# A change to a kernel

A Trainium2 kernel in Tile for eight cores. Each change is traced through the code before it is run; then its result is given, and at the end why.

## The inputs

From the reference program:

~~~python
D_MODEL = 2048
BATCH = 1
SEQ = 512
DEPTH = 1
CHUNK = 64
Q_BLOCK = 128
N_MIXERS = 3
N_HEADS = 4
HEAD_DIM = 256
ATTN_WIDTH = N_HEADS * HEAD_DIM
DIFF_QK_DIM = HEAD_DIM // 2
D_FF = -(-8 * D_MODEL // (3 * 256)) * 256
RMS_EPS = 1e-6
DIFF_EPS = 1e-5
ALIBI_MAX_EXP = 8.0
HI = lax.Precision.HIGHEST
kernel_name = "chunk_causal_hybrid_fox_stickbreak_diffattn"
_drawn_inputs = setup_float32
def setup_float32(seed: int = 0) -> dict:
    key = jax.random.key(0)
    keys = jax.random.split(key, 20)
    D, H, A = D_MODEL, N_HEADS, ATTN_WIDTH
    n_fox = len(range(0, DEPTH, N_MIXERS))
    n_sb = len(range(1, DEPTH, N_MIXERS))
    n_diff = len(range(2, DEPTH, N_MIXERS))
    def nrm(i, shape, scale):
        return jax.random.normal(keys[i], shape, jnp.float32) * scale
    return {
        "x": nrm(0, (BATCH, SEQ, D), 1.0),
        "norm_mix": 1.0 + nrm(1, (DEPTH, D), 0.02),
        "fox_w_in": nrm(2, (n_fox, D, 3 * A + H), D ** -0.5),
        "fox_b_f": 2.0 + nrm(3, (n_fox, H), 0.5),
        "fox_w_out": nrm(4, (n_fox, A, D), A ** -0.5),
        "sb_w_in": nrm(5, (n_sb, D, 3 * A), D ** -0.5),
        "sb_w_out": nrm(6, (n_sb, A, D), A ** -0.5),
        "diff_w_in": nrm(7, (n_diff, D, 3 * A), D ** -0.5),
        "diff_lambda_q1": nrm(8, (n_diff, DIFF_QK_DIM), 0.1),
        "diff_lambda_k1": nrm(9, (n_diff, DIFF_QK_DIM), 0.1),
        "diff_lambda_q2": nrm(10, (n_diff, DIFF_QK_DIM), 0.1),
        "diff_lambda_k2": nrm(11, (n_diff, DIFF_QK_DIM), 0.1),
        "diff_subln": 1.0 + nrm(12, (n_diff, HEAD_DIM), 0.02),
        "diff_w_out": nrm(13, (n_diff, A, D), A ** -0.5),
        "norm_ffn": 1.0 + nrm(14, (DEPTH, D), 0.02),
        "ffn_w_gate_up": nrm(15, (DEPTH, D, 2 * D_FF), D ** -0.5),
        "ffn_w_down": nrm(16, (DEPTH, D_FF, D), D_FF ** -0.5),
        "final_norm": 1.0 + nrm(17, (D,), 0.02),
    }
def setup_float32(seed=0):
    import zlib
    import numpy as np
    out = dict(_drawn_inputs(seed))
    spreads = {}
    factors = {'norm_mix': 4.331, 'norm_ffn': 4.0, 'final_norm': 2.822}
    for name, (base, spread) in spreads.items():
        noise = np.random.default_rng([zlib.crc32(name.encode()), seed]).standard_normal(out[name].shape)
        drawn = base * np.exp(spread * noise) if base else spread * noise
        out[name] = __import__('jax').numpy.asarray(drawn.astype(out[name].dtype))
    for name, factor in factors.items():
        out[name] = (out[name] * factor).astype(out[name].dtype)
    return out
def setup_inputs():
    return {k: jnp.asarray(v).astype(jnp.bfloat16) for k, v in setup_float32(0).items()}
~~~

## The kernel

This version passes the check below.

~~~python
from concourse import bass, mybir
from concourse.replica_groups import get_hbm_peer
BF = mybir.dt.bfloat16
F32 = mybir.dt.float32
F32R = mybir.dt.float32r
I32 = mybir.dt.int32
ACTF = mybir.ActivationFunctionType
ALU = mybir.AluOpType
AX = mybir.AxisListType
ET = mybir.EngineType
POOL = ET.Pool
C8 = ("core_a", "core_b", "hbm")
RG = [list(range(8))]
D, S, A, DFF = 2048, 512, 1024, 5632
FS = DFF // 8
NB, BR = 2, 256
P = 128
NEG = -1.0e30
def input_shard_spec():
    return {
        "x": (None, None, C8),
        "norm_mix": (None, C8),
        "fox_w_out": (None, None, C8),
        "ffn_w_down": (None, None, C8),
        "norm_ffn": (None, C8),
        "final_norm": (C8,),
    }
def kernel(tc, ins, outs):
    nc = tc.nc
    out = outs[0]
    SYNC = mybir.DependencyInfo(mybir.DependencyClass.Sync, mybir.DependencyReason.DATA)
    NOSYNC = mybir.DependencyInfo(mybir.DependencyClass.NoSync, mybir.DependencyReason.DATA)
    with (
        tc.sbuf_pool(name="sb", bufs=1) as sb,
        tc.sbuf_pool(name="wk", bufs=2) as wk,
        tc.psum_pool(name="pm", bufs=2) as pm,
        tc.psum_pool(name="pa", bufs=2) as pa,
        tc.psum_pool(name="pg", bufs=4) as pg,
    ):
        def T(shape, dt, name):
            return sb.tile(shape, dt, name=name)
        def bank(dt=F32, pool=pm, tag="mm", name="ps"):
            return pool.tile([P, 2048 // mybir.dt.size(dt)], dt, name=name, tag=tag)
        def after(inst, *deps):
            for d in deps:
                tc.add_manual_dep(inst.ins, d.ins.name, SYNC, reason="order")
        first = {}
        def mm(o, lhsT, rhs, owner, stop=False):
            f = first.get(id(owner))
            i = nc.tensor.matmul(o, lhsT=lhsT, rhs=rhs, start=f is None, stop=stop, skip_group_check=True)
            first.setdefault(id(owner), (i, owner))
            return i
        def rsqrt(v, n, name):
            h = T([P, n], F32, name + "h")
            u = T([P, n], F32, name + "u")
            nc.vector.tensor_scalar(u[:], v, 1.0 / D, 1e-6, ALU.mult, ALU.add)
            y = T([P, n], F32, name + "y")
            yi = y[:].bitcast(I32)
            nc.vector.tensor_scalar(yi, u[:].bitcast(I32), 1, None, ALU.logical_shift_right)
            nc.vector.tensor_scalar(h[:], u[:], -0.5, None, ALU.mult)
            nc.vector.tensor_scalar(yi, yi, -1.0, float(0x5F3759DF), ALU.mult, ALU.add)
            t = T([P, n], F32, name + "t")
            for _ in range(2):
                if n == 1:
                    nc.vector.scalar_tensor_tensor(out=t[:], in0=y[:], scalar=h[:], in1=y[:], op0=ALU.mult, op1=ALU.mult)
                else:
                    nc.vector.tensor_tensor(out=t[:], in0=y[:], in1=y[:], op=ALU.mult)
                    nc.vector.tensor_tensor(out=t[:], in0=t[:], in1=h[:], op=ALU.mult)
                nc.vector.scalar_tensor_tensor(out=y[:], in0=t[:], scalar=1.5, in1=y[:], op0=ALU.add, op1=ALU.mult)
            return y
        pidv = nc.vector.partition_id()
        par = pidv % 2
        npar = (pidv + 1) % 2
        hd = pidv // 2
        pid = nc.sync.partition_id()
        xs = T([P, 4, 256], BF, "xs")
        xv = ins["x"][0].rearrange("(t p) c -> p t c", p=P)
        gmT = T([P, 2], BF, "gmT")
        gfb = T([P, 2], BF, "gfb")
        bfb = T([P, 4], BF, "bfb")
        nc.scalar.dma_start(out=xs[:, 0:2, :], in_=xv[:, 0:2, :])
        nc.scalar.dma_start(out=gmT[:], in_=ins["norm_mix"][0].rearrange("(k c) -> c k", c=P))
        nc.scalar.dma_start(out=xs[:, 2:4, :], in_=xv[:, 2:4, :])
        nc.scalar.dma_start(out=bfb[:], in_=ins["fox_b_f"][0:1, :].broadcast_to([P, 4]))
        warm = T([P, 512], BF, "warm")
        nc.vector.memset(warm[:], 0.0)
        identb = T([P, P], BF, "identb")
        nc.gpsimd.memset(identb[:], 0.0)
        nc.gpsimd.affine_select(out=identb[:], in_=identb[:], compare_op=ALU.not_equal, fill=1.0, base=0, pattern=[[-1, P]], channel_multiplier=1)
        identr = T([P, P], F32R, "identr")
        nc.vector.tensor_copy(identr[:], identb[:])
        ident16 = T([P, P], F32R, "ident16")
        nc.vector.tensor_scalar(ident16[:], identb[:], -16.0, None, ALU.mult)
        maskl = T([P, 3 * P], BF, "maskl")
        nc.gpsimd.memset(maskl[:], 0.0)
        nc.gpsimd.affine_select(out=maskl[:], in_=maskl[:], compare_op=ALU.is_ge, fill=NEG, base=P, pattern=[[-1, 3 * P]], channel_multiplier=1)
        maskn = maskl[:, P:2 * P]
        onesb = T([P, 1], BF, "onesb")
        nc.vector.memset(onesb[:], 1.0)
        wm = [T([P, 8, 256], BF, "wm0")]
        wm1 = [T([P, 4, 256], BF, f"wm1{r}") for r in range(2)]
        wv = [T([P, 8, P], BF, f"wv{a}") for a in range(2)]
        wf = T([P, 2, 4], BF, "wf")
        wout = T([P, 8, 256], BF, "wout")
        gfin = T([P, 256], BF, "gfin")
        wga = [T([P, 8, 256], BF, f"wga{a}") for a in range(2)]
        wx = [T([P, 8, 768], BF, f"wx{a}") for a in range(2)]
        wub = [T([P, 8, 384], BF, f"wub{a}") for a in range(2)]
        wd = [w[:] for w in (wga[0], wga[1], wout, wm[0])]
        wd5 = wv[0][:].rearrange("p r c -> p (r c)").rearrange("p (j c) -> p j c", j=4)
        def wdown(t, r):
            return wd5[:, r] if t == 5 else wm1[r // 4][:, r % 4] if t == 4 else wd[t][:, r]
        xTs = [[T([P, BR], BF, f"xTs{b}{a}") for a in range(2)] for b in range(NB)]
        xT = [[T([P, 8, BR], BF, f"xT{b}{a}") for a in range(2)] for b in range(NB)]
        s1_s = T([P, 4, 5], F32, "s1_s")
        s1 = T([P, 8, 20], F32, "s1")
        QK = [T([P, 2, 2, BR], F32R, f"QK{b}") for b in range(NB)]
        V = T([P, 4, P], BF, "V")
        Qs = T([P, 2, P], F32R, "Qs")
        VP = T([P, 4, P], BF, "VP")
        OTs = [T([P, BR], BF, f"OTs{b}") for b in range(NB)]
        OT = [T([P, 8, BR], BF, f"OT{b}") for b in range(NB)]
        hs = [[T([P, BR], BF, f"hs{b}{a}") for a in range(2)] for b in range(NB)]
        hT = [T([P, 2, 8, S], BF, "hT")]
        hT = hT[0]
        st_s = [T([P, 2], F32, f"sts{b}") for b in range(NB)]
        st = [T([P, 8, 2], F32, f"st{b}") for b in range(NB)]
        acg = [T([P, 8, S], BF, f"acg{t}") for t in range(5)]
        acp = T([P, BR], BF, "acp")
        ac5 = T([P, 8, BR], BF, "ac5")
        fs_s = [T([P, 1 + i // 3], F32, f"fss{i}") for i in range(4)]
        fs = [T([P, 8, 1 + i // 3], F32, f"fs{i}") for i in range(4)]
        o_g = [xT[i // 2][i % 2][:].rearrange("p a b -> p (a b)").rearrange("p (r c) -> p r c", r=8) for i in range(4)]
        flat = lambda x: [y for z in x for y in (flat(z) if isinstance(z, list) else [z])]
        shared = flat([xT, s1, QK, VP, OT, hT, st, acg, acp, ac5, fs])
        win = ins["fox_w_in"][0].rearrange("(r a p) c -> a p r c", a=2, p=P)
        wgu_v = ins["ffn_w_gate_up"][0].rearrange("(r a p) c -> a p r c", a=2, p=P)
        wd_v = ins["ffn_w_down"][0].rearrange("(r q) c -> q r c", q=FS)
        moff = (pid % 2) * A + (pid // 2) * 256
        def load(o, i, *deps):
            d = nc.sync.dma_start(out=o, in_=i)
            after(d, *deps)
            return d
        with (
            tc.collective(replica_groups=RG, shared_outs=[t[:] for t in shared], sems=40) as cc,
            tc.manual_schedule(),
        ):
            semi = iter(cc.sems)
            lslot, lsrc = next(semi), []
            def gather(dst, src, pat="R p f -> S p R f", group=None, local=False):
                if group is not None:
                    if not group:
                        group.update(sem=next(semi), n=0, dst=[])
                    group["n"] += cc.remote_dma_broadcast_einops(dst, src, remote_sem=group["sem"], repeat=pat)
                    group["dst"].append(dst)
                    return
                sem = next(semi)
                lsem = lslot if local else None
                n = cc.remote_dma_broadcast_einops(dst, src, remote_sem=sem, repeat=pat, local_sem=lsem)
                if local:
                    lsrc.append(src)
                    if len(lsrc) == 4:
                        cc.wait_inc(lsem, 4 * nc.gpsimd.remote_dma_broadcast_local_sem_inc, acquire_for_writing=lsrc)
                cc.wait_inc(sem, n, acquire=[dst])
            def arrive(group):
                cc.wait_inc(group["sem"], group["n"], acquire=group["dst"])
            load(wm[0][:], win[0, :, :, bass.ds(moff, 256)])
            load(wf[:], ins["fox_w_in"][0].rearrange("(r a p) c -> r p a c", a=2, p=P)[bass.ds(pid, 1), :, :, 3 * A:3 * A + 4].rearrange("r p a c -> (r p) a c"))
            pw = bank(name="pw", pool=pg, tag="gu")
            def keep_warm(n, w=512):
                for _ in range(n):
                    nc.tensor.matmul(pw[:, 0:w], lhsT=warm[:, 0:P], rhs=warm[:, 0:w], start=True, stop=True)
            nc.scalar.preload_act_table_set("natural_log_exp_and_others")
            epsb = T([P, 1], F32, "epsb")
            nc.vector.memset(epsb[:], 1e-6)
            ssa = T([P, 2], F32, "ssa")
            gmf = T([P, 2], F32, "gmf")
            nc.vector.tensor_copy(gmf[:], gmT[:])
            ev = [[None] * 2 for _ in range(NB)]
            pxs = [None] * NB
            s1_group = {}
            for b in range(NB):
                px = pxs[b] = [bank(BF, name="px", pool=(pa, pm)[b], tag=("at", "mm")[b]) for _ in range(2)]
                for a in range(2):
                    for i in range(2):
                        nc.tensor.transpose(px[a][:, P * i:P * i + P], xs[:, 2 * b + i, P * a:P * a + P], identb[:])
                keep_warm(4 - 2 * b, 128)
                for a in range(2):
                    ev[b][a] = nc.vector.tensor_scalar(xTs[b][a][:], px[a][:, 0:BR], gmf[:, a:a + 1], None, ALU.mult)
                    if b == 0 and a == 0:
                        for i in range(2):
                            gather(xT[0][0][:, :, P * i:P * i + P], xTs[0][0][:, P * i:P * i + P])
                    elif b == 0:
                        gather(xT[0][a][:], xTs[0][a][:], group=s1_group)
            xsT = [[None, T([P, BR], BF, "xsT01")], [T([P, BR], BF, f"xsT1{a}") for a in range(2)]]
            jk = wk.tile([P, 256], BF, name="jk", tag="jk")
            jv = wk.tile([P, 256], BF, name="jv", tag="jk")
            for i in range(2):
                nc.scalar.activation(out=jk[:], in_=xs[:, i, :], func=ACTF.Square, accum_out=ssa[:, i:i + 1])
                nc.vector.tensor_tensor_reduce(out=jv[:], in0=xs[:, 2 + i, :], in1=xs[:, 2 + i, :], scale=1.0, scalar=0.0, op0=ALU.mult, op1=ALU.add, accum_out=s1_s[:, 2 + i, 4:5])
            nc.vector.tensor_copy(s1_s[:, 0:2, 4], ssa[:])
            for b, a in ((0, 1), (1, 0), (1, 1)):
                nc.scalar.copy(xsT[b][a][:], pxs[b][a][:, 0:BR])
            keep_warm(2)
            keep_warm(1, 128)
            pf = bank(name="pf", pool=pa, tag="at")
            for i in range(4):
                for a in range(2):
                    mm(pf[:, 4 * i:4 * i + 4], xTs[i // 2][a][:, P * (i % 2):P * (i % 2) + P], wf[:, a, :], pf, a == 1)
            sev = nc.vector.tensor_copy(s1_s[:, :, 0:4], pf[:, 0:16].rearrange("p (i c) -> p i c", i=4))
            gather(s1[:], s1_s[:].rearrange("p i c -> p (i c)"), group=s1_group)
            arrive(s1_group)
            for rh in range(2):
                load(wm1[rh][:], win[1, :, 4 * rh:4 * rh + 4, bass.ds(moff, 256)], *([] if rh else [sev]))
            rb = T([P, S], F32, "rb")
            pq = [None, None]
            qev = [None, None]
            def qk_part(b, a, hf, ks=range(8), c=slice(0, BR)):
                if pq[b] is None:
                    pq[b] = [bank(name="pq", pool=pg, tag="gu") for _ in range(2)]
                for k in ks:
                    w = wm[0][:, k] if a == 0 else wm1[k // 4][:, k % 4]
                    mm(pq[b][hf][:, c], w[:, P * hf:P * hf + P], xT[b][a][:, k, c], pq[b][hf], a == 1 and k == 7)
            def qk_half(b, a):
                for hf in range(2):
                    qk_part(b, a, hf)
            def qk_send(b):
                for hf in range(2):
                    qev[b] = nc.vector.tensor_tensor(out=QK[b][:, bass.ds(par, 1), hf, :], in0=pq[b][hf][:, 0:BR].unsqueeze(1), in1=rb[:, BR * b:BR * b + BR].unsqueeze(1), op=ALU.mult)
                sem = next(semi)
                for arm in tc.SwitchCoreId(engines=[POOL], n=128):
                    peer = get_hbm_peer(arm.pa)
                    s = arm.logical % 2
                    cc.remote_dma(QK[b][:, s], QK[b][:, s], remote_sem=sem, pid=peer.peer_pid, routing_id=peer.peer_routing_id, dma_engine_mask=peer.peer_dma_mask)
                cc.wait_inc(sem, 16, acquire=[QK[b][:]])
            pvs = [None, None]
            def v_part(b, a, i):
                if a == 0 and i == 0:
                    pvs[b] = [bank(name="pv") for _ in range(2)]
                for k in range(8):
                    mm(pvs[b][i][:, 0:P], xT[b][a][:, k, P * i:P * i + P], wv[a][:, k, :], pvs[b][i], a == 1 and k == 7)
            def v_half(b, a):
                for i in range(2):
                    v_part(b, a, i)
            def v_rows(b, i):
                o, p, r = V[:, 2 * b + i, :], pvs[b][i][:, 0:P], r1f[:, 2 * b + i:2 * b + i + 1]
                return nc.scalar.activation(out=o, in_=p, func=ACTF.Copy, scale=r)
            def bcast(cols, n, ident=identr):
                pb = bank(name="pb", pool=pa, tag="at")
                for i in range(n):
                    nc.tensor.matmul(pb[:, P * i:P * i + P], lhsT=cols[:, i:i + 1].broadcast_to([P, P]), rhs=ident[:], start=True, stop=True, skip_group_check=True)
                return pb
            for i in range(2):
                for hf in range(2):
                    qk_part(0, 0, hf, c=slice(P * i, P * i + P))
            sr = T([P, 4, 5], F32, "sr")
            sri = nc.vector.tensor_reduce(out=sr[:].rearrange("p i c -> p (i c)"), in_=s1[:].rearrange("p r i -> p i r"), axis=AX.X, op=ALU.add)
            gather(xT[1][0][:], xTs[1][0][:], local=True)
            after(cc.last_trigger, sri)
            for rh in range(2):
                load(wv[0][:, 4 * rh:4 * rh + 4], win[0, :, 4 * rh:4 * rh + 4, bass.ds(2 * A + pid * P, P)], *([] if rh else [sri]))
            r1 = T([P, 4], F32R, "r1")
            lnv = T([P, 4], F32, "lnv")
            nc.scalar.activation(out=lnv[:], in_=sr[:, :, 4], func=ACTF.Ln, bias=epsb[:], scale=1.0 / D)
            nc.scalar.activation(out=r1[:], in_=lnv[:], func=ACTF.Exp, scale=-0.5)
            r1f = r1[:].bitcast(F32)
            pb = bcast(r1, 4)
            bff = T([P, 4], F32, "bff")
            nc.vector.tensor_copy(bff[:], bfb[:])
            bfo = T([P, 1], F32, "bfo")
            nc.vector.tensor_copy(bfo[:], bff[:, bass.ds(hd, 1)])
            z = T([P, 4], F32, "z")
            nc.vector.tensor_tensor(out=z[:].unsqueeze(2), in0=sr[:, :, bass.ds(hd, 1)], in1=r1[:].unsqueeze(2), op=ALU.mult)
            nc.vector.tensor_scalar(z[:], z[:], bfo[:], None, ALU.add)
            na = T([P, 4], F32, "na")
            nc.vector.scalar_tensor_tensor(out=na[:], in0=z[:], scalar=-1.0, in1=z[:], op0=ALU.mult, op1=ALU.min)
            nc.scalar.activation(out=na[:], in_=na[:], func=ACTF.Exp)
            nc.scalar.activation(out=na[:], in_=na[:], func=ACTF.Ln, bias=1.0)
            nc.scalar.preload_act_table_set("exp_and_others")
            nc.vector.tensor_copy(rb[:], pb[:])
            ls = T([P, 4], F32R, "ls")
            nc.vector.scalar_tensor_tensor(out=ls[:], in0=z[:], scalar=0.0, in1=na[:], op0=ALU.min, op1=ALU.subtract)
            Y3 = T([P, S], F32, "Y3")
            Yx = T([P, 3 * P], F32, "Yx")
            Y = [Yx[:, 0:P], Yx[:, P:3 * P]]
            def cum():
                p = bcast(ls, 4, ident16)
                nc.vector.tensor_tensor_scan(Y3[:, 0:BR], warm[:, 0:BR], p[:, 0:BR], 0.0, ALU.add, ALU.add)
                nc.vector.tensor_tensor(out=Y[0], in0=Y3[:, 0:P], in1=maskn, op=ALU.add)
                i = nc.vector.tensor_tensor(out=Y[1], in0=Y3[:, 0:BR], in1=maskl[:, 0:BR], op=ALU.add)
                nc.scalar.copy(lsb[:], p[:, BR:S])
                return i
            lsb = T([P, BR], F32, "lsb")
            def cum_late():
                nc.vector.tensor_tensor_scan(Y3[:, BR:S], warm[:, 0:BR], lsb[:], Y3[:, BR - 1:BR], ALU.add, ALU.add)
                nc.vector.tensor_tensor(out=Y3[:, BR:S], in0=Y3[:, BR:S], in1=maskl[:, bass.ds(npar * P, BR)], op=ALU.add)
            sev0 = []
            def scores(b, i):
                qt = 3 if b else i
                W = P * (qt + 1)
                ps = bank(name="ps", pool=pg, tag="gu")
                for kb in range(b + 1):
                    kw = min(BR, W - BR * kb)
                    for hf in range(2):
                        q = Qs[:, hf, :] if b else QK[b][:, 0, hf, P * i:P * i + P]
                        mm(ps[:, BR * kb:BR * kb + kw], q, QK[kb][:, 1, hf, 0:kw], ps, hf == 1)
                yt = Y3[:] if b else Y[qt]
                sf = wk.tile([P, 512], F32, name="sf", tag="tg")
                m = wk.tile([P, 1], F32, name="m")
                nc.vector.tensor_tensor_reduce(out=sf[:, 0:W], in0=ps[:, 0:W], in1=yt, scale=1.0 / 16, scalar=-3.0e38, op0=ALU.add, op1=ALU.max, accum_out=m[:])
                sev0.append(nc.vector.tensor_scalar(m[:], m[:], -1.0, None, ALU.mult))
                return qt, W, sf, m
            def expo(sc):
                qt, W, sf, m = sc
                pe = wk.tile([P, 512], BF, name="pe", tag="pe")
                l = wk.tile([P, 1], F32, name="l")
                nc.scalar.activation(out=pe[:, 0:W], in_=sf[:, 0:W], func=ACTF.Exp, bias=m[:], accum_out=l[:])
                return qt, W, pe, l
            def normalise(sc):
                qt, W, pe, l = sc
                nc.vector.reciprocal(l[:], l[:])
                nc.vector.tensor_scalar(pe[:, 0:W], pe[:, 0:W], l[:], None, ALU.mult)
            def p_rows(sc):
                qt, W, pe, l = sc
                pp = bank(BF, name="pp", pool=pa, tag="at")
                for kb in range(qt + 1):
                    nc.tensor.transpose(pp[:, P * kb:P * kb + P], pe[:, P * kb:P * kb + P], identb[:])
                pT = wk.tile([P, 4, P], BF, name="pT")
                nc.vector.tensor_copy(pT[:, 0:qt + 1, :].rearrange("p a b -> p (a b)"), pp[:, 0:W])
                return pT
            oev = [None, None]
            def pv_mm(b, pTs):
                po = bank(name="po")
                if b == 0:
                    for i in range(2):
                        for kb in range(i + 1):
                            mm(po[:, P * i:P * i + P], V[:, kb, :], pTs[i][:, kb, :], po, kb == i)
                    oev[b] = nc.scalar.copy(OTs[b][:], po[:, 0:BR])
                else:
                    for i, v in enumerate((V, VP)):
                        for kb in range(4):
                            mm(po[:, P * i:P * i + P], v[:, kb, :], pTs[0][:, kb, :], po, kb == 3)
                    for i, h in enumerate((par, npar)):
                        oev[b] = nc.vector.tensor_copy(OTs[b][:, bass.ds(h * P, P)], po[:, P * i:P * i + P])
                gather(OT[b][:], OTs[b][:], local=b == 0)
            def v_send():
                sem = next(semi)
                for arm in tc.SwitchCoreId(engines=[POOL], n=128):
                    peer = get_hbm_peer(arm.pa)
                    cc.remote_dma(VP[:], V[:], remote_sem=sem, pid=peer.peer_pid, routing_id=peer.peer_routing_id, dma_engine_mask=peer.peer_dma_mask)
                cc.wait_inc(sem, 16, acquire=[VP[:]])
            xhi = [T([P, 2, BR], BF, f"xhi{b}") for b in range(NB)]
            r2c = [None, None]
            r2b = T([P, S], F32, "r2b")
            stv = [None, None]
            hev = [[None] * 2 for _ in range(NB)]
            def outproj(b):
                sq = wk.tile([P, 2, BR], BF, name="sq")
                pys = [bank(name="py", pool=pg, tag="gu") for _ in range(2)]
                for a, py in enumerate(pys):
                    if (b, a) == (0, 0):
                        for i in range(2):
                            mm(py[:, P * i:P * i + P], xs[:, i, P * a:P * a + P], identb[:], py, False)
                    for r in range(8):
                        if b == 0:
                            mm(py[:, 0:BR], wout[:, r, P * a:P * a + P], OT[b][:, r, :], py, r == 7)
                        else:
                            o = OT[b][:].rearrange("p (h s) (f c) -> p h f s c", s=2, f=2)[:, r // 2, r % 2]
                            mm(py[:, 0:BR].rearrange("p (s c) -> p s c", s=2), wout[:, r, P * a:P * a + P], o, py, r == 7)
                    if b or a:
                        xf = wk.tile([P, 512], F32, name="xf", tag="tg")
                        nc.vector.tensor_tensor(out=xf[:, 0:BR], in0=py[:, 0:BR], in1=xsT[b][a][:], op=ALU.add)
                        py = xf
                    hev[b][a] = nc.scalar.activation(out=hs[b][a][:], in_=py[:, 0:BR], func=ACTF.Copy, scale=gff[:, a:a + 1])
                    gather(hT[:, a, :, BR * b:BR * b + BR], hs[b][a][:], local=a == 0 and b == 0)
                    yield
                    nc.scalar.activation(out=sq[:, a, :], in_=py[:, 0:BR], func=ACTF.Square)
                    nc.vector.tensor_copy(xhi[b][:, a, :], py[:, 0:BR])
                    yield sq
            def stats_send(b, sq):
                pst = bank(name="pst", pool=pa, tag="at")
                for i in range(2):
                    for a in range(2):
                        mm(pst[:, i:i + 1], sq[:, a, P * i:P * i + P], onesb[:], pst, a == 1)
                stv[b] = nc.vector.tensor_copy(st_s[b][:], pst[:, 0:2])
                gather(st[b][:], st_s[b][:])
            def stats_recv(b):
                v2 = wk.tile([P, 2], F32, name="v2")
                nc.vector.tensor_reduce(out=v2[:], in_=st[b][:].rearrange("p r i -> p i r"), axis=AX.X, op=ALU.add)
                r2c[b] = rsqrt(v2[:], 2, f"r2{b}")
            def r2bcast(b):
                r2r = wk.tile([P, 2], F32R, name="r2r")
                nc.vector.tensor_copy(r2r[:], r2c[b][:])
                p = bcast(r2r, 2)
                nc.vector.tensor_scalar(r2b[:, BR * b:BR * b + BR], p[:, 0:BR], 0.5, None, ALU.mult)
            for ks in (range(4), range(4, 8)):
                for hf in range(2):
                    qk_part(0, 1, hf, ks)
            qk_send(0)
            for rh in range(2):
                load(wv[1][:, 4 * rh:4 * rh + 4], win[1, :, 4 * rh:4 * rh + 4, bass.ds(2 * A + pid * P, P)], *([] if rh else [qev[0]]))
            qk_part(1, 0, 0)
            bni = cum()
            gather(xT[1][1][:], xTs[1][1][:], local=True)
            after(cc.last_trigger, bni)
            gff = T([P, 2], F32, "gff")
            qk_part(1, 0, 1, range(4))
            v_part(0, 0, 0)
            sc = [expo(scores(0, i)) for i in range(2)]
            v_part(0, 0, 1)
            qk_part(1, 0, 1, range(4, 8))
            v_part(0, 1, 0)
            load(gfb[:], ins["norm_ffn"][0].rearrange("(k c) -> c k", c=P), sev0[0])
            load(wout[:], ins["fox_w_out"][0].rearrange("(k p) c -> p k c", p=P))
            load(wga[0][:, 0:4], wgu_v[0, :, 0:4, bass.ds(pid * FS, 256)])
            for c in sc:
                normalise(c)
            pT0 = [p_rows(sc[0])]
            v_rows(0, 0)
            v_part(0, 1, 1)
            pT0.append(p_rows(sc[1]))
            v_rows(0, 1)
            cum_late()
            qk_part(1, 1, 0, range(4))
            pv_mm(0, pT0)
            qk_part(1, 1, 0, range(4, 8))
            qk_part(1, 1, 1)
            qk_send(1)
            load(wga[0][:, 4:8], wgu_v[0, :, 4:8, bass.ds(pid * FS, 256)], qev[1])
            load(wx[0][:, 0:3, 0:320], wgu_v[0, :, 0:3, bass.ds(pid * FS + DFF, 320)])
            nc.vector.tensor_copy(gff[:], gfb[:])
            v_half(1, 0)
            o0 = outproj(0)
            next(o0)
            nc.vector.tensor_copy(Qs[:], QK[1][:, 0, :, bass.ds(par * P, P)])
            v_half(1, 1)
            for i in range(2):
                vev = v_rows(1, i)
            v_send()
            load(wx[0][:, 3:8, 0:320], wgu_v[0, :, 3:8, bass.ds(pid * FS + DFF, 320)], vev)
            load(wga[1][:, 0:4], wgu_v[1, :, 0:4, bass.ds(pid * FS, 256)])
            sc = scores(1, 0)
            next(o0)
            sc = expo(sc)
            next(o0)
            load(wga[1][:, 4:8], wgu_v[1, :, 4:8, bass.ds(pid * FS, 256)], hev[0][1])
            load(wx[1][:, 0:4, 0:320], wgu_v[1, :, 0:4, bass.ds(pid * FS + DFF, 320)])
            normalise(sc)
            sq0 = next(o0)
            def silu_mul(g, u, n, rows, dst):
                w = rows.stop - rows.start
                tg = wk.tile([P, 512], F32, name="tg", tag="tg")
                ur = wk.tile([P, 512], F32, name="ur", tag="ur", bufs=1)
                th = wk.tile([P, 512], F32, name="th", tag="th", bufs=1)
                nc.vector.tensor_tensor(out=tg[0:n, 0:w], in0=g, in1=r2b[0:n, rows], op=ALU.mult)
                nc.scalar.activation(out=th[0:n, 0:w], in_=tg[0:n, 0:w], func=ACTF.Tanh)
                nc.vector.scalar_tensor_tensor(out=ur[0:n, 0:w], in0=u, scalar=2.0, in1=r2b[0:n, rows], op0=ALU.mult, op1=ALU.mult)
                nc.vector.scalar_tensor_tensor(out=tg[0:n, 0:w], in0=th[0:n, 0:w], scalar=1.0, in1=tg[0:n, 0:w], op0=ALU.add, op1=ALU.mult)
                return nc.vector.tensor_tensor(out=dst, in0=ur[0:n, 0:w], in1=tg[0:n, 0:w], op=ALU.mult)
            acg_group = {}
            aev = {}
            def gate_small(b):
                rows = slice(BR * b, BR * b + BR)
                pgs = [bank(name="pgu", pool=pg, tag="gu") for _ in range(2)]
                for a in range(2):
                    for g, w in enumerate((wga[a], wx[a])):
                        for t, p in enumerate(pgs):
                            for r in range(8):
                                mm(p[:, BR * g:BR * g + BR], w[:, r, P * t:P * t + P], hT[:, a, r, rows], p, a == 1 and r == 7)
                            yield pgs
            def gate_small_out(b, pgs):
                rows = slice(BR * b, BR * b + BR)
                for t, p in enumerate(pgs):
                    acs = wk.tile([P, 512], BF, name="acs", tag="acs", bufs=3)
                    aev[b, t] = silu_mul(p[:, 0:BR], p[:, BR:2 * BR], P, rows, acs[:, 0:BR])
                    gather(acg[t][:, :, rows], acs[:, 0:BR], group=acg_group)
            def gate_big(t):
                o = P * (t - 2)
                ps2 = [bank(name="pgu", pool=pg, tag="gu") for _ in range(2)]
                for g in range(2):
                    for a in range(2):
                        for r in range(8):
                            mm(ps2[g][:], wx[a][:, r, 384 + o:384 + o + P] if g == 0 else wub[a][:, r, o:o + P], hT[:, a, r, :], ps2[g], a == 1 and r == 7)
                acs = wk.tile([P, 512], BF, name="acs", tag="acs", bufs=3)
                aev[t] = silu_mul(ps2[0][:], ps2[1][:], P, slice(0, S), acs[:])
                gather(acg[t][:], acs[:], group=acg_group if t < 4 else None)
            def gate_half():
                p = bank(name="pgu", pool=pg, tag="gu")
                for a in range(2):
                    for r in range(8):
                        mm(p[:], wx[a][:, r, 256:384], hT[:, a, r, :], p, a == 1 and r == 7)
                u = wk.tile([64, S], F32, name="u", bufs=1)
                nc.scalar.copy(u[:], p[64:128, :])
                acs = wk.tile([P, 512], BF, name="acs", tag="acs", bufs=3)
                aev[5] = silu_mul(u[:], p[0:64, :], 64, slice(0, S), acs[0:64, :])
                sem = next(semi)
                for arm in tc.SwitchCoreId(engines=[POOL], n=128):
                    peer = get_hbm_peer(arm.pa)
                    s = arm.logical % 2
                    dst = acp[64 * s:64 * s + 64, :]
                    cc.remote_dma(dst, acs[0:64, BR * (1 - s):BR * (1 - s) + BR], remote_sem=sem, pid=peer.peer_pid, routing_id=peer.peer_routing_id, dma_engine_mask=peer.peer_dma_mask)
                    cc.remote_dma(dst, acs[0:64, BR * s:BR * s + BR], remote_sem=sem, pid=arm.pa.pnc, routing_id=arm.pa.rid, dma_engine_mask=peer.peer_dma_mask)
                cc.wait_inc(sem, 32, acquire=[acp[:]])
                gather(ac5[:], acp[:], group=acg_group)
            q = gate_small(0)
            next(q)
            next(q)
            pT1 = [p_rows(sc)]
            next(q)
            stats_send(0, sq0)
            pv_mm(1, pT1)
            stats_recv(0)
            load(wx[1][:, 4:8, 0:320], wgu_v[1, :, 4:8, bass.ds(pid * FS + DFF, 320)], oev[1])
            for _ in range(3):
                next(q)
            *_, sq1 = outproj(1)
            load(wx[0][:, 0:4, 320:768], wgu_v[0, :, 0:4, bass.ds(pid * FS + 256, 448)])
            next(q)
            p0 = next(q)
            r2bcast(0)
            stats_send(1, sq1)
            load(wx[0][:, 4:8, 320:768], wgu_v[0, :, 4:8, bass.ds(pid * FS + 256, 448)], hev[1][1])
            for rh in range(2):
                load(wx[1][:, 4 * rh:4 * rh + 4, 320:768], wgu_v[1, :, 4 * rh:4 * rh + 4, bass.ds(pid * FS + 256, 448)], *([stv[1]] if rh == 0 else []))
            for a in range(2):
                for rh in range(2):
                    load(wub[a][:, 4 * rh:4 * rh + 4, :], wgu_v[a, :, 4 * rh:4 * rh + 4, bass.ds(pid * FS + DFF + 320, 384)])
            load(gfin[:], ins["final_norm"][:].unsqueeze(0).broadcast_to([P, 256]))
            gate_small_out(0, p0)
            stats_recv(1)
            for p1 in gate_small(1):
                pass
            r2bcast(1)
            gate_small_out(1, p1)
            for t in (0, 1, 2, 5, 3, 4):
                src = wd_v[P * t + (64 if t > 1 else 0):][0:P] if t < 5 else None
                if t < 4:
                    load(wd[t], src, aev[1, 1])
                elif t == 4:
                    for rh in range(2):
                        load(wm1[rh][:], src[:, 4 * rh:4 * rh + 4], aev[1, 1])
                else:
                    for s in range(2):
                        load(wd5[64 * s:64 * s + 64], ins["ffn_w_down"][0].rearrange("(j s q) c -> s q j c", s=2, q=FS)[s, 256:320], aev[1, 1])
            gate_big(2)
            gate_half()
            gate_big(3)
            arrive(acg_group)
            gate_big(4)
            nc.scalar.preload_act_table_set("abs_reciprocal_sqrt_and_small")
            def finish(rt, pieces, hold=None):
                o2 = o_g[rt].rearrange("p r c -> p (r c)")
                v3 = wk.tile([P, 1], F32, name="v3")
                nc.vector.tensor_reduce(out=v3[:], in_=fs[rt][:], axis=AX.XY, op=ALU.add)
                r3 = T([P, 1], F32, f"r3{rt}")
                nc.scalar.activation(out=r3[:], in_=v3[:], func=ACTF.Abs_reciprocal_sqrt, bias=epsb[:], scale=1.0 / D)
                c0 = 0
                for w, eng in pieces:
                    nc.vector.tensor_scalar(o2[:, c0:c0 + w], o2[:, c0:c0 + w], r3[:], None, ALU.mult)
                    if eng is not None:
                        eng.dma_start(out=out[0, P * rt:P * rt + P, c0:c0 + w], in_=o2[:, c0:c0 + w])
                    c0 += w
            class Rows:
                def __init__(self, rt, c0, w):
                    self.rt, self.c0, self.w = rt, c0, w
                    self.pd = bank(name="pd", pool=pg, tag="gu")
                    for c in range(c0, c0 + w, 64):
                        o = c % P
                        mm(self.pd[:, c - c0:c - c0 + 64], xhi[rt // 2][:, c // P, P * (rt % 2):P * (rt % 2) + P], identb[:, o:o + 64], self.pd, False)
                def part(self, ts):
                    rt, c0, w, o = self.rt, self.c0, self.w, self.pd[:, 0:self.w]
                    for t in ts:
                        if t < 5:
                            for r in range(8):
                                mm(o, acg[t][:, r, P * rt:P * rt + P], wdown(t, r)[:, c0:c0 + w], self.pd, t == 4 and r == 7)
                        else:
                            for j in range(4):
                                mm(o, ac5[:, 2 * j + rt // 2, P * (rt % 2):P * (rt % 2) + P], wdown(5, j)[:, c0:c0 + w], self.pd, False)
                def send(self, n, last):
                    rt, c0, w = self.rt, self.c0, self.w
                    jk2 = wk.tile([P, 256], BF, name="jk2", tag="jk")
                    o_s = wk.tile([P, 256], BF, name="o_s")
                    def square():
                        nc.scalar.activation(out=jk2[:, 0:w], in_=self.pd[:, 0:w], func=ACTF.Square, accum_out=fs_s[rt][:, n:n + 1])
                    if last:
                        square()
                    oi = nc.vector.tensor_tensor(out=o_s[:, 0:w], in0=self.pd[:, 0:w], in1=gfin[:, c0:c0 + w], op=ALU.mult)
                    if not last:
                        square()
                    if last:
                        gather(fs[rt][:], fs_s[rt][:])
                    gather(o_g[rt][:, :, c0:c0 + w], o_s[:, 0:w], group=ogroup if rt == 3 else None)
                    return oi
            sp, act = nc.sync, nc.scalar
            ogroup = {}
            rows = [Rows(rt, 0, 256) for rt in range(2)]
            for x in rows:
                x.part((0, 1, 2, 5, 3))
            for x in rows:
                x.part((4,))
                x.send(0, True)
            rows = Rows(2, 0, 256)
            rows.part((0, 1, 2, 5, 3, 4))
            for rt in range(2):
                finish(rt, ((1024, sp), (1024, sp)))
            rows.send(0, True)
            rows = Rows(3, 0, 192)
            rows.part((0, 1, 2, 5, 3, 4))
            finish(2, ((1024, sp), (1024, None)))
            rows.send(0, False)
            rows = Rows(3, 192, 64)
            rows.part((0, 1, 2, 5, 3, 4))
            oi = rows.send(1, True)
            arrive(ogroup)
            late = sp.dma_start(out=out[0, 2 * P:3 * P, 1024:2048], in_=o_g[2].rearrange("p r c -> p (r c)")[:, 1024:2048])
            after(late, oi)
            finish(3, ((256, act), (512, sp), (640, act), (640, sp)))
~~~

## The check

Each version is built for the chip and then run in the instruction-level simulator with its race detector on. The run must end, and the outputs must be finite and agree with the reference within bounds. A version can fail by a data race, a semaphore race, a deadlock, NaN or inf, wrong values, a read of memory that it has not written, or a refusal by the build. The simulator fills memory that was never written with NaN and refuses most reads of bytes that still belong to an earlier tile. Tile gives a tile its slot at its first write; tiles of one tag take their slots in the order in which the code first writes them, while other ready work may be reordered; a deadlock over slots is found when the kernel is built. The race detector takes semaphore waits and drains, with what follows from them, as order. Queue order serves between TensorE's matmuls and transposes, except in the row-tile case below; on another engine it does not order a compute instruction's write after an earlier compute instruction's read, whatever the distance. It also counts as data races, when nothing orders them, two engines on one PSUM bank and 32-partition quadrant, reads included; two matmuls from different row tiles of one tiling mode into one bank and quadrant; and two Pool instructions in which different Q7 cores both read or both write the same 16 partitions, the cores being counted from each operand's start partition. A wait on an engine's compute instruction covers its earlier compute instructions. Most reads of SBUF or PSUM bytes last written under another tensor's name are refused, padding included.

## Change 1, to the kernel above

~~~diff
--- before.py
+++ after.py
@@ -146,22 +146,21 @@
             tc.manual_schedule(),
         ):
             semi = iter(cc.sems)
-            lslot, lsrc = next(semi), []
-            def gather(dst, src, pat="R p f -> S p R f", group=None, local=False):
-                if group is not None:
-                    if not group:
-                        group.update(sem=next(semi), n=0, dst=[])
-                    group["n"] += cc.remote_dma_broadcast_einops(dst, src, remote_sem=group["sem"], repeat=pat)
-                    group["dst"].append(dst)
+            lsem, lsrc, linc = next(semi), [], [0]
+            def sent(src, n):
+                lsrc.append(src)
+                linc[0] += n
+            def gather(dst, src, pat="R p f -> S p R f", group=None):
+                sem = next(semi) if not group else group["sem"]
+                n = cc.remote_dma_broadcast_einops(dst, src, remote_sem=sem, repeat=pat, local_sem=lsem)
+                sent(src, nc.gpsimd.remote_dma_broadcast_local_sem_inc)
+                if group is None:
+                    cc.wait_inc(sem, n, acquire=[dst])
                     return
-                sem = next(semi)
-                lsem = lslot if local else None
-                n = cc.remote_dma_broadcast_einops(dst, src, remote_sem=sem, repeat=pat, local_sem=lsem)
-                if local:
-                    lsrc.append(src)
-                    if len(lsrc) == 4:
-                        cc.wait_inc(lsem, 4 * nc.gpsimd.remote_dma_broadcast_local_sem_inc, acquire_for_writing=lsrc)
-                cc.wait_inc(sem, n, acquire=[dst])
+                if not group:
+                    group.update(sem=sem, n=0, dst=[])
+                group["n"] += n
+                group["dst"].append(dst)
             def arrive(group):
                 cc.wait_inc(group["sem"], group["n"], acquire=group["dst"])
             load(wm[0][:], win[0, :, :, bass.ds(moff, 256)])
@@ -231,7 +230,8 @@
                 for arm in tc.SwitchCoreId(engines=[POOL], n=128):
                     peer = get_hbm_peer(arm.pa)
                     s = arm.logical % 2
-                    cc.remote_dma(QK[b][:, s], QK[b][:, s], remote_sem=sem, pid=peer.peer_pid, routing_id=peer.peer_routing_id, dma_engine_mask=peer.peer_dma_mask)
+                    cc.remote_dma(QK[b][:, s], QK[b][:, s], remote_sem=sem, local_sem=lsem, pid=peer.peer_pid, routing_id=peer.peer_routing_id, dma_engine_mask=peer.peer_dma_mask)
+                sent(QK[b][:], 16)
                 cc.wait_inc(sem, 16, acquire=[QK[b][:]])
             pvs = [None, None]
             def v_part(b, a, i):
@@ -255,7 +255,7 @@
                     qk_part(0, 0, hf, c=slice(P * i, P * i + P))
             sr = T([P, 4, 5], F32, "sr")
             sri = nc.vector.tensor_reduce(out=sr[:].rearrange("p i c -> p (i c)"), in_=s1[:].rearrange("p r i -> p i r"), axis=AX.X, op=ALU.add)
-            gather(xT[1][0][:], xTs[1][0][:], local=True)
+            gather(xT[1][0][:], xTs[1][0][:])
             after(cc.last_trigger, sri)
             for rh in range(2):
                 load(wv[0][:, 4 * rh:4 * rh + 4], win[0, :, 4 * rh:4 * rh + 4, bass.ds(2 * A + pid * P, P)], *([] if rh else [sri]))
@@ -342,12 +342,13 @@
                             mm(po[:, P * i:P * i + P], v[:, kb, :], pTs[0][:, kb, :], po, kb == 3)
                     for i, h in enumerate((par, npar)):
                         oev[b] = nc.vector.tensor_copy(OTs[b][:, bass.ds(h * P, P)], po[:, P * i:P * i + P])
-                gather(OT[b][:], OTs[b][:], local=b == 0)
+                gather(OT[b][:], OTs[b][:])
             def v_send():
                 sem = next(semi)
                 for arm in tc.SwitchCoreId(engines=[POOL], n=128):
                     peer = get_hbm_peer(arm.pa)
-                    cc.remote_dma(VP[:], V[:], remote_sem=sem, pid=peer.peer_pid, routing_id=peer.peer_routing_id, dma_engine_mask=peer.peer_dma_mask)
+                    cc.remote_dma(VP[:], V[:], remote_sem=sem, local_sem=lsem, pid=peer.peer_pid, routing_id=peer.peer_routing_id, dma_engine_mask=peer.peer_dma_mask)
+                sent(V[:], 16)
                 cc.wait_inc(sem, 16, acquire=[VP[:]])
             xhi = [T([P, 2, BR], BF, f"xhi{b}") for b in range(NB)]
             r2c = [None, None]
@@ -372,7 +373,7 @@
                         nc.vector.tensor_tensor(out=xf[:, 0:BR], in0=py[:, 0:BR], in1=xsT[b][a][:], op=ALU.add)
                         py = xf
                     hev[b][a] = nc.scalar.activation(out=hs[b][a][:], in_=py[:, 0:BR], func=ACTF.Copy, scale=gff[:, a:a + 1])
-                    gather(hT[:, a, :, BR * b:BR * b + BR], hs[b][a][:], local=a == 0 and b == 0)
+                    gather(hT[:, a, :, BR * b:BR * b + BR], hs[b][a][:])
                     yield
                     nc.scalar.activation(out=sq[:, a, :], in_=py[:, 0:BR], func=ACTF.Square)
                     nc.vector.tensor_copy(xhi[b][:, a, :], py[:, 0:BR])
@@ -401,7 +402,7 @@
                 load(wv[1][:, 4 * rh:4 * rh + 4], win[1, :, 4 * rh:4 * rh + 4, bass.ds(2 * A + pid * P, P)], *([] if rh else [qev[0]]))
             qk_part(1, 0, 0)
             bni = cum()
-            gather(xT[1][1][:], xTs[1][1][:], local=True)
+            gather(xT[1][1][:], xTs[1][1][:])
             after(cc.last_trigger, bni)
             gff = T([P, 2], F32, "gff")
             qk_part(1, 0, 1, range(4))
@@ -471,7 +472,7 @@
             def gate_small_out(b, pgs):
                 rows = slice(BR * b, BR * b + BR)
                 for t, p in enumerate(pgs):
-                    acs = wk.tile([P, 512], BF, name="acs", tag="acs", bufs=3)
+                    acs = wk.tile([P, 512], BF, name="acs", tag="acs", bufs=7)
                     aev[b, t] = silu_mul(p[:, 0:BR], p[:, BR:2 * BR], P, rows, acs[:, 0:BR])
                     gather(acg[t][:, :, rows], acs[:, 0:BR], group=acg_group)
             def gate_big(t):
@@ -481,7 +482,7 @@
                     for a in range(2):
                         for r in range(8):
                             mm(ps2[g][:], wx[a][:, r, 384 + o:384 + o + P] if g == 0 else wub[a][:, r, o:o + P], hT[:, a, r, :], ps2[g], a == 1 and r == 7)
-                acs = wk.tile([P, 512], BF, name="acs", tag="acs", bufs=3)
+                acs = wk.tile([P, 512], BF, name="acs", tag="acs", bufs=7)
                 aev[t] = silu_mul(ps2[0][:], ps2[1][:], P, slice(0, S), acs[:])
                 gather(acg[t][:], acs[:], group=acg_group if t < 4 else None)
             def gate_half():
@@ -491,15 +492,16 @@
                         mm(p[:], wx[a][:, r, 256:384], hT[:, a, r, :], p, a == 1 and r == 7)
                 u = wk.tile([64, S], F32, name="u", bufs=1)
                 nc.scalar.copy(u[:], p[64:128, :])
-                acs = wk.tile([P, 512], BF, name="acs", tag="acs", bufs=3)
+                acs = wk.tile([P, 512], BF, name="acs", tag="acs", bufs=7)
                 aev[5] = silu_mul(u[:], p[0:64, :], 64, slice(0, S), acs[0:64, :])
                 sem = next(semi)
                 for arm in tc.SwitchCoreId(engines=[POOL], n=128):
                     peer = get_hbm_peer(arm.pa)
                     s = arm.logical % 2
                     dst = acp[64 * s:64 * s + 64, :]
-                    cc.remote_dma(dst, acs[0:64, BR * (1 - s):BR * (1 - s) + BR], remote_sem=sem, pid=peer.peer_pid, routing_id=peer.peer_routing_id, dma_engine_mask=peer.peer_dma_mask)
-                    cc.remote_dma(dst, acs[0:64, BR * s:BR * s + BR], remote_sem=sem, pid=arm.pa.pnc, routing_id=arm.pa.rid, dma_engine_mask=peer.peer_dma_mask)
+                    cc.remote_dma(dst, acs[0:64, BR * (1 - s):BR * (1 - s) + BR], remote_sem=sem, local_sem=lsem, pid=peer.peer_pid, routing_id=peer.peer_routing_id, dma_engine_mask=peer.peer_dma_mask)
+                    cc.remote_dma(dst, acs[0:64, BR * s:BR * s + BR], remote_sem=sem, local_sem=lsem, pid=arm.pa.pnc, routing_id=arm.pa.rid, dma_engine_mask=peer.peer_dma_mask)
+                sent(acs[0:64, :], 32)
                 cc.wait_inc(sem, 32, acquire=[acp[:]])
                 gather(ac5[:], acp[:], group=acg_group)
             q = gate_small(0)
@@ -579,7 +581,7 @@
                 def send(self, n, last):
                     rt, c0, w = self.rt, self.c0, self.w
                     jk2 = wk.tile([P, 256], BF, name="jk2", tag="jk")
-                    o_s = wk.tile([P, 256], BF, name="o_s")
+                    o_s = wk.tile([P, 256], BF, name="o_s", bufs=5)
                     def square():
                         nc.scalar.activation(out=jk2[:, 0:w], in_=self.pd[:, 0:w], func=ACTF.Square, accum_out=fs_s[rt][:, n:n + 1])
                     if last:
@@ -612,6 +614,7 @@
             rows.part((0, 1, 2, 5, 3, 4))
             oi = rows.send(1, True)
             arrive(ogroup)
+            cc.wait_inc(lsem, linc[0], acquire_for_writing=lsrc)
             late = sp.dma_start(out=out[0, 2 * P:3 * P, 1024:2048], in_=o_g[2].rearrange("p r c -> p (r c)")[:, 1024:2048])
             after(late, oi)
             finish(3, ((256, act), (512, sp), (640, act), (640, sp)))
~~~

### Trace

1. The diff, hunk by hunk.
 - `gather`: the `local` flag goes. Every broadcast now carries `local_sem=lsem`, and `sent` appends its source to `lsrc` and adds its increment to `linc[0]`. The wait after four local sends goes.
 - `qk_send`: `local_sem=lsem`, `sent(QK[b][:], 16)`.
 - The gathers of `xT[1][0]`, `OT`, `hT` and `xT[1][1]` lose `local=`.
 - `v_send`: `local_sem`, `sent(V[:], 16)`.
 - `gate_small_out`, `gate_big`, `gate_half`: tag `acs` goes from 3 to 7 slots.
 - `gate_half`: two sends with `local_sem`, `sent(acs[0:64, :], 32)`.
 - `send`: `o_s` goes from 2 to 5 slots.
 - Tail: after `arrive(ogroup)`, one `cc.wait_inc(lsem, linc[0], acquire_for_writing=lsrc)`.

2. Does the rewritten `gather` treat its groups correctly? With `group=None`, `not group` is true, so `sem = next(semi)`, and the wait follows for `n`. With an empty dict a new semaphore is taken, then `group.update(sem=sem, n=0, dst=[])`, then `n` is added. On a later call the dict is filled and `group["sem"]` is reused. For `s1_group`, the sends are `xT[0][1]` and `s1`, so `n` sums two increments. `acg_group` and `ogroup` follow the same rule. The remote side keeps its counts.

3. Does the semaphore supply hold? One is taken for `lsem`, as `lslot` took one before. Each ungrouped gather, group and peer send takes one, as before. Demand on the 40 does not change.

4. Does the final count agree with what is sent? A broadcast adds `remote_dma_broadcast_local_sem_inc`, the unit the old `4 * ...` wait used. In `qk_send` and `v_send` a core runs one arm of `SwitchCoreId`, with one `remote_dma`: 16 each. `gate_half` runs two in its arm: 32. `sent` stands outside the arm loops, so it runs once per call, not once per arm. All sends precede the tail wait. The total is the sum of all increments, so no subset can meet it, and there is only one wait on `lsem`. No semaphore race shows.

5. Does removing the wait after four sends leave a buffer unprotected? Its sources were `xTs[1][0]`, `xTs[1][1]`, `OTs[0]` and `hs[0][0]`. Each is a `bufs=1` tile with its own name in `sb`, written once before its send, with no later writer. `QK` and `V` have own tiles too: the peer send of `QK[b][:, s]` reads one half while the other half arrives. `V` is written by `v_rows` before `v_send` and only read later. These sources survive until the tail.

6. Does the growth fit? Per partition, with tiles padded to 32 bytes:
 - `xs` through `onesb`: 5248.
 - Weights and `gfin`: 61984 (`wx` 24576, `wub` 12288, `wga` 8192, the rest 16928).
 - `xTs` through `fs`: 104128 (`acg` 40960, `xT` 16384, `hT` 16384, `QK` 8192, `OT` 8192, the rest 14016).
 - Later `T` tiles: 13120 (`rb`, `r2b`, `Y3`, `xhi` at 2048 each, `Yx` and `xsT` 1536 each, `lsb` 1024, small ones 832).
 - `wk`: `jk` 1024, `jv` 1024, `tg` 4096, `pe` 2048, `pT` 2048, `sq` 2048, `ur` 2048, `th` 2048, `u` 2048, `acs` 7 × 1024 = 7168, `o_s` 5 × 512 = 2560, and `m`, `l`, `v2`, `r2r`, `v3` 320: 28480.
 The sum is 212960. The Trainium skill's SBUF page gives about 208 KiB usable. That leaves next to nothing, so the arithmetic does not settle whether it fits.

7. Which sources in `wk` must now stay live until the tail wait? `lsrc` holds views of `acs` and `o_s` tiles, and the tail wait names them all in `acquire_for_writing`. It is therefore an accessor of each, and a tile is released only after all its accessors. For `o_s` the sends are rt 0, rt 1, rt 2, rt 3 at 192 columns and rt 3 at 64 columns: five tiles in five slots. That one closes.

8. The same count for `acs`, in the order in which the code writes them:
 - `gate_small_out(0, p0)`: t = 0, 1 take slots 0 and 1.
 - `gate_small_out(1, p1)`: t = 0, 1 take slots 2 and 3.
 - `gate_big(2)`: slot 4.
 - `gate_half()`: slot 5.
 - `gate_big(3)`: slot 6.
 - `gate_big(4)`: an eighth tile, with no slot left.
 The eighth tile's first write is the last `tensor_tensor` of `silu_mul`, with `dst=acs[:]`. It needs the release of an earlier `acs` tile.

9. Can any of the first seven be released before that write? Each was given to `sent(...)`: six through `gather`, the sixth through `sent(acs[0:64, :], 32)`. Their common last accessor is the tail `cc.wait_inc(lsem, linc[0], ...)`. `arrive(acg_group)` stands before `gate_big(4)`, but it acquires only the destinations `acg` and `ac5`, and the tail wait still holds the sources.

10. Can the tail wait be reached without the eighth tile? Its count includes the broadcast of `acg[4]`, whose source is that tile. It also follows `arrive(ogroup)`, and those sends need row products with `t == 4`, which read `acg[4]`. So the write waits for a release, the release for the tail wait, and the tail wait for the send of what is written. With three slots the old code had no such cycle, because the `acs` sends had no local semaphore and no later accessor.

11. Forecast: the cycle over the `acs` slots does not depend on timing, since eight tiles must be live at once in seven slots. The slot allocator should find it at build, before any run. If the builder did not count the tail wait as an accessor, the eighth write would instead race the first send's read, but the printed `acquire_for_writing=lsrc` points to the deadlock. Space is tight and is the second risk.

Verdict before the run: it deadlocks (chance of passing: 5 in 100).

### Result

The version deadlocked.

~~~text
concourse.bass_interp.DeadlockException: Deadlock detected!
Tile acs_1681 (needed by I-1689, InstTensorTensor from kernel.py::460) is waiting for a slot of tag 'acs' (without tag= or offset=, a tile's tag is its name) of pool 'wk' (bufs=7); all of that tag's slots are held by acs_1135, acs_1145, acs_1243, acs_1253, acs_1305, acs_1334, acs_1636.
If the tiles on a line above must be live at the same time, raise bufs= for their tag or give some of them another tag.
Core 0, ins I-1690, InstRemoteDMABroadcastHostgenTriggerAnt from kernel.py::155 deadlocked waiting for instruction I-1689, InstTensorTensor from kernel.py::460 to complete in instruction I-1690
Core 0, ins I-1691, InstRemoteWaitInc from kernel.py::158 deadlocked waiting for instruction I-1690, InstRemoteDMABroadcastHostgenTriggerAnt from kernel.py::155 to complete in instruction I-1691
Core 0, ins I-1775, InstMatmult from kernel.py::50 deadlocked waiting for instruction I-1691, InstRemoteWaitInc from kernel.py::158 to complete in instruction I-1775
Core 0, ins I-1776, InstMatmult from kernel.py::50 deadlocked waiting for instruction I-1691, InstRemoteWaitInc from kernel.py::158 to complete in instruction I-1776
Core 0, ins I-1776, InstMatmult from kernel.py::50 deadlocked waiting for instruction I-1775, InstMatmult from kernel.py::50 to start in instruction I-1776
Core 0, ins I-1777, InstMatmult from kernel.py::50 deadlocked waiting for instruction I-1776, InstMatmult from kernel.py::50 to start in instruction I-1777
Core 0, ins I-1779, InstMatmult from kernels/tile_ow
~~~

## Trying a fix

Steps 8 to 10 found it: `acs_1681`, first written by I-1689, is the `acs` tile of `gate_big(4)`, and the seven listed holders are its predecessors, kept by the tail wait's `lsrc`. I-1690 is its broadcast, I-1691 that gather's wait. The message is cut. Eight tiles need eight slots.

~~~diff
--- before.py
+++ after.py
@@ -473,5 +473,5 @@
                 rows = slice(BR * b, BR * b + BR)
                 for t, p in enumerate(pgs):
-                    acs = wk.tile([P, 512], BF, name="acs", tag="acs", bufs=7)
+                    acs = wk.tile([P, BR], BF, name="acn", tag="acn", bufs=4)
                     aev[b, t] = silu_mul(p[:, 0:BR], p[:, BR:2 * BR], P, rows, acs[:, 0:BR])
                     gather(acg[t][:, :, rows], acs[:, 0:BR], group=acg_group)
@@ -483,5 +483,5 @@
                         for r in range(8):
                             mm(ps2[g][:], wx[a][:, r, 384 + o:384 + o + P] if g == 0 else wub[a][:, r, o:o + P], hT[:, a, r, :], ps2[g], a == 1 and r == 7)
-                acs = wk.tile([P, 512], BF, name="acs", tag="acs", bufs=7)
+                acs = wk.tile([P, 512], BF, name="acs", tag="acs", bufs=4)
                 aev[t] = silu_mul(ps2[0][:], ps2[1][:], P, slice(0, S), acs[:])
                 gather(acg[t][:], acs[:], group=acg_group if t < 4 else None)
@@ -493,5 +493,5 @@
                 u = wk.tile([64, S], F32, name="u", bufs=1)
                 nc.scalar.copy(u[:], p[64:128, :])
-                acs = wk.tile([P, 512], BF, name="acs", tag="acs", bufs=7)
+                acs = wk.tile([P, 512], BF, name="acs", tag="acs", bufs=4)
                 aev[5] = silu_mul(u[:], p[0:64, :], 64, slice(0, S), acs[0:64, :])
                 sem = next(semi)
~~~

Two calls of `gate_small_out` make four `acn` tiles of 512 bytes; `gate_big(2)`, `gate_half`, `gate_big(3)` and `gate_big(4)` make four `acs` tiles of 1024. Each has a slot until the tail wait. Together they take 6144 bytes instead of 7168, so the trace's total falls by 1024 to 211936. The five `o_s` tiles already fit. The remaining risk is a local count that the deadlock hid, such as the 16 per peer send; it looks small. Chance of passing: 84 in 100.

The patched version passed the check.

The run confirms that eight tiles in four `acn` and four `acs` slots close the deadlock, that the pools fit and that the local counts, 16 per peer send included, are met in the simulator; the patched version was not run on a chip. It does not prove the byte totals, nor either tag's hunks alone. The patch cures the fault, adds no order and keeps every part of the change but the seven `acs` slots.

## Why change 1 failed

The rule comes from the code and the message: tiles that stay live until one common wait need a slot each, and the wait cannot be met while its count includes a send whose source still lacks a slot.

On a chip. The build stops while the instructions are being ordered, so no program exists and nothing reaches a chip.

The trace in hindsight. Steps 8 to 10 decided it, and the run of the patched version bears them out.

Step 11 left open whether the closing wait counts as an accessor; the stuck slots settle that it does. The space risk named there is smaller in the patched version, which by the same arithmetic uses 1024 bytes less and was accepted.

To carry over. When a change defers the release of send sources to one shared closing wait, count under each tag every tile that the wait holds, and any other tile that must be live beside them before it is met, across all functions that use the tag, and compare with `bufs=`.
